# A change to a kernel

A Trainium2 kernel in raw Bass. Each change is traced through the code before it is run; then its result is given, and at the end why.

## The inputs

From the reference program:

~~~python
D_MODEL = 1024
BATCH = 1
SEQ = 256
DEPTH = 2
N_MIXERS = 4
RMS_EPS = 1e-6
LN_EPS = 1e-5
MLA_HEADS = 16
MLA_Q_RANK = 384
MLA_KV_RANK = 256
MLA_NOPE = 64
MLA_ROPE = 32
MLA_V = 64
ROPE_BASE = 10000.0
Q_BLOCK = 128
LRU_WIDTH = D_MODEL
LRU_HEADS = 8
LRU_HEAD_DIM = LRU_WIDTH // LRU_HEADS
CONV_WIDTH = 4
LRU_C = 8.0
POOL_WINDOWS = (2, 4, 8, 16)
POOL_GROUP = D_MODEL // len(POOL_WINDOWS)
GMLP_WIDTH = D_MODEL
GMLP_GROUPS = 4
GMLP_GROUP_DIM = GMLP_WIDTH // GMLP_GROUPS
GMLP_CHUNK = 128
D_FF = 3584
N_EXPERTS = 8
TOP_K = 2
MOE_BLOCK = 256
kernel_name = "hybrid_interleaved_mla_rglru_pool_gmlp_moe"
~~~

The reference program's inputs, by name, type and shape:

~~~text
x: float32 [1, 256, 1024]
positions: int32 [1, 256]
norm_mix: float32 [2, 1024]
norm_ffn: float32 [2, 1024]
norm_final: float32 [1024]
mla_w_in: float32 [1, 1024, 672]
mla_q_norm: float32 [1, 384]
mla_kv_norm: float32 [1, 256]
mla_w_uq: float32 [1, 384, 1536]
mla_w_ukv: float32 [1, 256, 2048]
mla_w_o: float32 [1, 1024, 1024]
lru_w_in: float32 [1, 1024, 2048]
lru_conv_w: float32 [1, 4, 1024]
lru_conv_b: float32 [1, 1024]
lru_w_a: float32 [1, 8, 128, 128]
lru_b_a: float32 [1, 1024]
lru_w_x: float32 [1, 8, 128, 128]
lru_b_x: float32 [1, 1024]
lru_lam: float32 [1, 1024]
lru_w_out: float32 [1, 1024, 1024]
pool_w_grp: float32 [0, 4, 256, 256]
pool_scale: float32 [0, 1024]
gmlp_w_in: float32 [0, 1024, 2048]
gmlp_ln_g: float32 [0, 1024]
gmlp_ln_b: float32 [0, 1024]
gmlp_w_s: float32 [0, 4, 128, 128]
gmlp_b_s: float32 [0, 4, 128]
gmlp_w_out: float32 [0, 1024, 1024]
ffn_w_gate: float32 [1, 1024, 3584]
ffn_w_up: float32 [1, 1024, 3584]
ffn_w_down: float32 [1, 3584, 1024]
moe_w_router: float32 [1, 1024, 8]
moe_w_gate: float32 [1, 8, 1024, 3584]
moe_w_up: float32 [1, 8, 1024, 3584]
moe_w_down: float32 [1, 8, 3584, 1024]
~~~

## The kernel

This version passes the check below. Parts that the changes do not touch are left out, as marked.

~~~python
from contextlib import ExitStack
import numpy as np
import concourse.bass as bass
from concourse import mybir
F32 = mybir.dt.float32
F32R = mybir.dt.float32r
BF16 = mybir.dt.bfloat16
I32 = mybir.dt.int32
ALU = mybir.AluOpType
ACT = mybir.ActivationFunctionType
AX = mybir.AxisListType.X
P = 128
BANK = 512
# ... lines 14 to 16 left out
def trunk(nc, x, positions, norm_mix, norm_ffn, norm_final, mla_w_in, mla_q_norm, mla_kv_norm,
# ... lines 18 to 20 left out
    T, D = x.shape[1], x.shape[2]
    TT, KT = T // P, D // P
# ... lines 23 to 30 left out
    F = ffn_w_gate.shape[2]
    E = moe_w_router.shape[2]
    STEPS = F // BANK
    SLOT_TOKENS = P
    SLOTS = 6
    UNIT = 2048
    CONV = lru_conv_w.shape[1]
    assert T == 256 and D == 1024 and F % BANK == 0 and LAT == 672
    with ExitStack() as ctx:
        def sb(stack, name, shape, dt):
            return stack.enter_context(nc.sbuf_tensor(name, shape, dt))
        def sem(name):
            return ctx.enter_context(nc.semaphore(name))
        raw = sb(ctx, "raw", [P, SLOTS, UNIT], F32)
        w_hi = sb(ctx, "w_hi", [P, SLOTS, UNIT], F32R)
        w_lo = sb(ctx, "w_lo", [P, SLOTS, UNIT], F32R)
        res = sb(ctx, "res", [P, TT, D], F32)
        ident = sb(ctx, "ident", [P, P], F32)
        pos_col = sb(ctx, "pos_col", [P, TT], F32)
        par = sb(ctx, "par", [P, 64], F32)
        inv_freq = sb(ctx, "inv_freq", [P, HALF], F32)
        ang = sb(ctx, "ang", [P, TT, HALF], F32)
        trig = sb(ctx, "trig", [P, 2, TT, HALF], F32)
        sumsq = sb(ctx, "sumsq", [P, 4], F32)
        rstd = sb(ctx, "rstd", [P, 4], F32)
# ... lines 56 to 62 stand in the diff
            xn_mla = sb(s, "xn_mla", [P, TT, D], F32)
            xTh_mla = sb(s, "xTh_mla", [P, KT, T], F32R)
            xTl_mla = sb(s, "xTl_mla", [P, KT, T], F32R)
            q = sb(s, "q", [P, TT, HEADS, QK], F32)
            k = sb(s, "k", [P, TT, HEADS, QK], F32)
            mask = sb(s, "mask", [P, 2 * P], F32)
        with ExitStack() as s:
            gain_ffn = sb(s, "gain_ffn", [P, D], F32)
            xn_ffn = sb(s, "xn_ffn", [P, TT, D], F32)
            xTh_ffn = sb(s, "xTh_ffn", [P, KT, T], F32R)
            xTl_ffn = sb(s, "xTl_ffn", [P, KT, T], F32R)
            hid_f = sb(s, "hid_f", [P, TT, BANK], F32)
            hTh_f = sb(s, "hTh_f", [P, TT, 4, P], F32R)
            hTl_f = sb(s, "hTl_f", [P, TT, 4, P], F32R)
        with ExitStack() as s:
            gain_lru = sb(s, "gain_lru", [P, 2 * D], F32)
            xn_lru = sb(s, "xn_lru", [P, TT, D], F32)
            xTh_lru = sb(s, "xTh_lru", [P, KT, T], F32R)
# ... lines 81 to 89 stand in the diff
            xTh_moe = sb(s, "xTh_moe", [P, KT, T], F32R)
            xTl_moe = sb(s, "xTl_moe", [P, KT, T], F32R)
            xn_hi = sb(s, "xn_hi", [P, TT, D], F32R)
            hid_m = sb(s, "hid_m", [P, BANK], F32)
            hTh_m = sb(s, "hTh_m", [P, 4, P], F32R)
# ... lines 95 to 97 left out
            before = sb(s, "before", [P, P], F32)
# ... lines 99 to 108 left out
            with ExitStack() as s2:
                gain_moe = sb(s2, "gain_moe", [P, D], F32)
                xn_moe = sb(s2, "xn_moe", [P, TT, D], F32)
            with ExitStack() as s2:
                y_hi = sb(s2, "y_hi", [P, D], F32R)
                y_lo = sb(s2, "y_lo", [P, D], F32R)
            with ExitStack() as s2:
                gain_out = sb(s2, "gain_out", [P, D], F32)
                xn_out = sb(s2, "xn_out", [P, TT, D], F32)
        latent = res[:, :, 0:LAT]
# ... lines 119 to 125 left out
        rope_area = res[:, 1, LAT:LAT + HEADS * HALF].rearrange("p (h c) -> p h c", c=HALF)
        qkT = gain_mla.rearrange("p (b n) -> p b n", b=2)
        v = xn_mla
        probs = res[:, 0, 0:6 * P].rearrange("p (b n) -> p b n", b=2)
        probs_T = res[:, 1, 0:6 * P].rearrange("p (b n) -> p b n", b=2)
        att = res[:, 0, 6 * P:8 * P].rearrange("p (a b) -> p a b", b=32)
        mx, nmx, tot, inv = att[:, 0], att[:, 1], att[:, 2], att[:, 3]
        Q_BANKS = [(4, 5, 6), (0, 1, 2)]
# ... lines 134 to 139 stand in the diff
        xn_lo = xTl_moe.rearrange("p k t -> p (k t)").rearrange("p (a d) -> p a d", a=TT)
        landed = [sem(f"landed{n}") for n in range(SLOTS)]
        hi_done = [sem(f"hi_done{n}") for n in range(SLOTS)]
        lo_done = [sem(f"lo_done{n}") for n in range(SLOTS)]
        used = [sem(f"used{n}") for n in range(SLOTS)]
        FFN_BASE = 2
        LRU_BASE = FFN_BASE + STEPS
        MOE_BASE = [LRU_BASE + (13 - s + SLOTS - 1) // SLOTS for s in range(SLOTS)]
        def mla_use(n):
            return n % SLOTS, n // SLOTS + 1
        def lru_use(n):
            return n % SLOTS, LRU_BASE + n // SLOTS + 1
# ... lines 152 to 155 left out
        ffn_added = sem("ffn_added")
        lru_added = sem("lru_added")
        moe_over = sem("moe_over")
        pass_over = sem("pass_over")
        var_ready = sem("var_ready")
        rstd_ready = sem("rstd_ready")
        mult_in = sem("mult_in")
        mult_ready = sem("mult_ready")
        small_in = sem("small_in")
        gain_in = [sem(f"gain_in{n}") for n in range(6)]
# ... lines 166 to 211 left out
        sp_exp = sem("sp_exp")
        sp_in = sem("sp_in")
        xbr_ps = sem("xbr_ps")
        xbr_copied = sem("xbr_copied")
        gate_ps = sem("gate_ps")
        gate_copied = sem("gate_copied")
        xc_ready = sem("xc_ready")
# ... lines 219 to 225 stand in the diff
        gelu_ready = sem("gelu_ready")
        y_ready = sem("y_ready")
        yT_hi = sem("yT_hi")
        yT_lo = sem("yT_lo")
        out_ps = sem("out_ps")
# ... lines 231 to 257 left out
        added = sem("added")
# ... lines 259 to 271 left out
        L_X, L_AX, L_G, L_OUT = 0, 4, 5, 9
# ... lines 273 to 284 left out
        def load(sp, use, src):
# ... lines 286 to 289 left out
            dst = raw[:, s, 0:a * b].rearrange("p (a b) -> p a b", b=b)
            sp.dma_start(dst, src).then_inc(landed[s], 16)
        def split_hi(act, use, width=UNIT):
            s, n = use
            act.wait_ge(landed[s], n * 16)
            if not isinstance(n, int) or n > 1:
                act.wait_ge(used[s], n - 1)
            act.activation(w_hi[:, s, 0:width], raw[:, s, 0:width], ACT.Copy).then_inc(hi_done[s], 1)
        def split_lo(eng, use, width=UNIT):
            s, n = use
            eng.wait_ge(hi_done[s], n)
            eng.tensor_tensor(w_lo[:, s, 0:width], raw[:, s, 0:width], w_hi[:, s, 0:width].bitcast(F32),
                              ALU.subtract).then_inc(lo_done[s], 1)
# ... lines 303 to 305 left out
        def product(pe, out_ap, terms, start=True, stop=True, marks=()):
            marks = dict(marks)
            for n, (sh, sl, mh, ml) in enumerate(terms):
                first, last = start and n == 0, stop and n == len(terms) - 1
                lone = dict(skip_group_check=True) if not (start and stop) else {}
                pe.matmul(out_ap, sh, mh, start=first, stop=False, **lone)
                pe.matmul(out_ap, sh, ml, start=False, stop=False, **lone)
                mm = pe.matmul(out_ap, sl, mh, start=False, stop=last, **lone)
                if n in marks:
                    mm.then_inc(marks[n], 1)
# ... lines 316 to 324 left out
        def xT_high(act, phase, dst):
            for t in range(TT):
                for h in range(2):
                    act.wait_ge(xT_ps, 4 * phase + 2 * t + h + 1)
                    act.activation(dst[:, 4 * h:4 * h + 4, t * P:(t + 1) * P],
                                   psum[:, 2 * t + h].rearrange("p (a b) -> p a b", b=P),
                                   ACT.Copy).then_inc(xT_hi, 1)
        def xT_low(dve, phase, dst, high):
            for t in range(TT):
                for h in range(2):
                    dve.wait_ge(xT_hi, 4 * phase + 2 * t + h + 1)
                    area = (slice(None), slice(4 * h, 4 * h + 4), slice(t * P, (t + 1) * P))
                    dve.tensor_tensor(dst[area], psum[:, 2 * t + h].rearrange("p (a b) -> p a b", b=P),
                                      high[area].bitcast(F32), ALU.subtract).then_inc(xT_lo, 1)
        block = ctx.enter_context(nc.Block())
        @block.sync
        def _(sp):
            for t in range(TT):
                sp.dma_start(res[:, t, :], x[0, t * P:(t + 1) * P, :]).then_inc(x_in[t], 16)
# ... lines 344 to 346 left out
            sp.dma_start(res[:], x[0].rearrange("(t p) d -> p t d", p=P)).then_inc(x_again, 16)
# ... lines 348 to 368 left out
            n_pass = sp.value_load(n_pass_i[0:1, 0:1], min_val=1, max_val=2)
# ... lines 370 to 378 left out
        def _(pool):
            links = [0]
            def link(ins):
                links[0] += 1
                ins.then_inc(pool_link, 1)
                pool.wait_ge(pool_link, links[0])
            def gain(n, dst, src):
                pool.dma_start(dst, src.partition_broadcast(P)).then_inc(gain_in[n], 16)
# ... lines 387 to 412 left out
            pool.dma_start(gain_mla[:, 0:QR], mla_q_norm[0].partition_broadcast(P)).then_inc(gain_in[1], 16)
# ... lines 414 to 448 left out
            with pool.Fori(0, STEPS) as i:
                split_lo(pool, (SLOTS - 1, i + FFN_BASE + 1))
            pool.wait_ge(xn_ready, 2 * TT)
            gain(3, gain_lru[:, 0:D], norm_mix[1])
# ... lines 453 to 458 stand in the diff
            pool.dma_start(wr[:], moe_w_router[0].rearrange("(k p) e -> p k e", p=P)).then_inc(wr_in, 16)
            pool.memset(ones[:], 1.0).then_inc(moe_const, 1)
            pool.memset(before[:], 1.0).then_inc(moe_const, 1)
            pool.wait_ge(moe_const, 2)
# ... lines 463 to 468 left out
            pool.memset(key[:], -1.0).then_inc(moe_const, 1)
            inverse_roots(6)
            pool.wait_ge(plan_ready, 1)
            n_pass = pool.value_load(n_pass_i[0:1, 0:1], min_val=1, max_val=2)
# ... lines 473 to 483 stand in the diff
        @block.scalar
        def _(act):
            def copy(dst, src):
                return act.activation(dst, src, ACT.Copy)
            for n in range(W_IN, W_UQ):
                split_hi(act, mla_use(n), IN_TILES[n][1] * LAT)
            xT_high(act, 0, xTh_mla)
            for n in range(W_UQ, W_UKV):
                split_hi(act, mla_use(n), UQ)
            act.wait_ge(angles, 1)
            act.activation(trig[:], red[:], ACT.Sin).then_inc(trig_ready, 1)
            for t in range(TT):
                for b, (c0, c1) in enumerate([(0, BANK), (BANK, LAT)]):
                    if t == TT - 1 and b == 1:
                        act.wait_ge(used[mla_use(W_UQ - 1)[0]], 1)
                    else:
                        act.wait_ge(lat_ps, 2 * t + b + 1)
                    copy(latent[:, t, c0:c1], psum[:, 4 + 2 * t + b, 0:c1 - c0]).then_inc(lat_ready, 1)
            for n in range(W_UKV, W_O):
                split_hi(act, mla_use(n), UKV)
            for t in range(TT):
                for b, n in enumerate([4, 1]):
# ... lines 506 to 508 left out
            for t in range(TT):
                for b in range(3):
                    if t == TT - 1 and b == 2:
                        act.wait_ge(used[mla_use(W_UKV - 1)[0]], mla_use(W_UKV - 1)[1])
# ... lines 513 to 518 left out
            for t in range(TT):
                for b in (0, 1):
                    act.wait_ge(kv_ps, 4 * t + b + 1)
                    src = psum[:, KV_BANKS[t][b]].rearrange("p (h c) -> p h c", h=4)
                    copy(k[:, t, 4 * b:4 * b + 4, 0:NOPE], src[:, :, 0:NOPE]).then_inc(kv_copied_a, 1)
# ... lines 524 to 527 left out
            def qk_copy(h):
                act.wait_ge(qkT_ps, h + 1)
                copy(qkT[0:QK, h % 2, :], psum[0:QK, h % 2, :]).then_inc(qkT_ready, 1)
            def exps(h):
                act.wait_ge(max_ready, h + 1)
                b = h % 2
                for r, (c0, c1) in enumerate([(0, P), (P, 3 * P)]):
                    act.activation(probs[:, b, c0:c1], probs[:, b, c0:c1], ACT.Exp, scale=SCALE,
                                   bias=nmx[:, 2 * b + r:2 * b + r + 1],
                                   accum_out=tot[:, 2 * b + r:2 * b + r + 1]).then_inc(exp_ready, 1)
            def pT_copy(h):
                act.wait_ge(probsT_ps, h + 1)
                copy(probs_T[:, h % 2, :], psum[:, 4 + h % 2, 0:3 * P]).then_inc(probsT_ready, 1)
            def o_high(g):
                act.wait_ge(o_ps, g + 1)
                copy(xTh_mla[:, g, :], psum[:, 6 + g % 2, 0:T]).then_inc(o_hi, 1)
# ... lines 544 to 552 left out
            xT_high(act, 1, xTh_ffn)
            with act.Fori(0, STEPS) as i:
                for s in range(4):
                    split_hi(act, (s, i + FFN_BASE + 1))
                act.wait_ge(fg_ps, i + 1)
                act.activation(hid_f[:, 0], psum[:, 0], ACT.Tanh, scale=0.5).then_inc(f_tanh, 1)
                for s in range(4, 6):
                    split_hi(act, (s, i + FFN_BASE + 1))
                act.wait_ge(used[1], i + FFN_BASE + 1)
                act.activation(hid_f[:, 1], psum[:, 2], ACT.Tanh, scale=0.5).then_inc(f_tanh, 1)
                for t in range(TT):
                    act.wait_ge(fT_ps, i * TT + t + 1)
# ... lines 565 to 607 stand in the diff
                    act.wait_ge(gate_ps, c // 2 + 1)
# ... lines 609 to 637 stand in the diff
            copy(wr_hi[:], wr[:]).then_inc(wr_hi_s, 1)
            act.wait_ge(top_diff, 1)
            act.activation(rs[:, 3], rs[:, 2], ACT.Exp).then_inc(top_exp, 1)
            act.wait_ge(plan_ready, 1)
            n_pass = act.value_load(n_pass_i[0:1, 0:1], min_val=1, max_val=2)
            def xg_high(n):
                for b in range(2):
                    act.wait_ge(gather_ps, n * 2 + (b - 1))
                    copy(xg_hi[:, 4 * b:4 * b + 4, :],
                         psum[:, 6 + b].rearrange("p (a b) -> p a b", b=P)).then_inc(xg_hi_s, 1)
            def onehot_T_copy(n):
                act.wait_ge(ohT_ps, n)
                copy(onehot_T[:], psum[:, 1, 256:512].rearrange("p (a b) -> p a b", b=P)).then_inc(ohT_ready, 1)
            def use(s, step):
                return s, step + (MOE_BASE[s] + 1)
            def step_work(step, more=True, first=None, last=None):
                if first is not None:
                    act.wait_ge(used[5], use(5, step)[1] - 1)
                    for b in range(2):
                        copy(y_hi[:, b * BANK:(b + 1) * BANK], psum[:, 4 + b]).then_inc(y_hi_s, 1)
                split_hi(act, use(4, step))
                act.wait_ge(mg_ps, step + 1)
                act.activation(hid_m[:, 0:256], psum[:, 0, 0:256], ACT.Tanh, scale=0.5).then_inc(m_tanh, 1)
                split_hi(act, use(5, step))
                act.wait_ge(used[1], use(1, step)[1])
                act.activation(hid_m[:, 256:512], psum[:, 2, 0:256], ACT.Tanh, scale=0.5).then_inc(m_tanh, 1)
                for b in range(2):
                    if b == 1 and more:
                        for s in (0, 1):
                            split_hi(act, use(s, step + 1))
                    act.wait_ge(mT_ps, step * 2 + (b + 1))
                    copy(hTh_m[:, 2 * b:2 * b + 2],
# ... lines 670 to 674 left out
                if more:
                    for s in (2, 3):
                        split_hi(act, use(s, step + 1))
            def expert_work(p, e, more):
                step, count = p * (E * STEPS) + e * STEPS, p * (E + 1) + e
                step_work(step, first=count)
                with act.Fori(1, STEPS - 1) as j:
                    step_work(step + j)
                step_work(step + (STEPS - 1), more=more, last=count)
# ... lines 684 to 697 stand in the diff
            transpose_tokens(pe, 0, xn_mla)
            pe.wait_ge(xT_lo, 4)
            for t in range(TT):
                if t == 1:
# ... lines 702 to 704 left out
                for b, (c0, c1) in enumerate([(0, BANK), (BANK, LAT)]):
                    terms, marks = [], {}
                    last = t == TT - 1 and b == 1
                    for n, (k0, nk) in enumerate(IN_TILES):
# ... lines 709 to 711 left out
                        for a in range(nk):
                            tok = slice(t * P, (t + 1) * P)
                            terms.append((xTh_mla[:, k0 + a, tok], xTl_mla[:, k0 + a, tok],
                                          unit(w_hi, s, LAT)[:, a, c0:c1], unit(w_lo, s, LAT)[:, a, c0:c1]))
                        if last:
                            marks[len(terms) - 1] = used[s]
                    if not last:
                        marks[len(terms) - 1] = lat_ps
                    product(pe, psum[:, 4 + 2 * t + b, 0:c1 - c0], terms, marks=marks)
# ... lines 721 to 828 left out
            with pe.Fori(0, STEPS) as i:
# ... lines 830 to 850 left out
                half_layer(0, 1, 2, {3: used[0], 7: used[1]})
                transpose_hidden(0)
                half_layer(1, 1, 3, {3: used[2], 7: used[3]})
                for s in (4, 5):
                    ready(pe, (s, i + FFN_BASE + 1))
# ... lines 856 to 861 left out
                down(1, 1, {1: used[4], 3: used[5]})
            transpose_tokens(pe, 2, xn_lru)
            pe.wait_ge(xT_lo, 12)
            def channels(first, c, bank, done):
                s, n = lru_use(first + c // 2)
                if c % 2 == 0:
                    ready(pe, (s, n))
                cols = slice((c % 2) * P, (c % 2 + 1) * P)
# ... lines 870 to 894 stand in the diff
            pe.wait_ge(wr_lo_s, 1)
            for t in range(TT):
                tok = slice(t * P, (t + 1) * P)
                product(pe, psum[:, 4 + t, 0:E], [(xTh_moe[:, a, tok], xTl_moe[:, a, tok], wr_hi[:, a], wr_lo[:, a])
# ... lines 899 to 908 left out
            n_pass = pe.value_load(n_pass_i[0:1, 0:1], min_val=1, max_val=2)
            def gather(n):
                pe.wait_ge(onehot_ready, n * 2)
                for b in range(2):
                    for a in range(4):
                        kt = 4 * b + a
                        for t in range(TT):
                            cols = slice(kt * P, (kt + 1) * P)
# ... lines 917 to 924 left out
            def use(s, step):
                return s, step + (MOE_BASE[s] + 1)
            def expert_step(step, first=None, last=None):
# ... lines 928 to 962 left out
                if last is not None:
                    pe.wait_ge(added, last * 4 + 5)
# ... lines 965 to 974 left out
            def combine(count, t):
# ... lines 976 to 979 left out
                else:
                    pe.wait_ge(added, count * 4 + 3)
# ... lines 982 to 986 left out
            with pe.Fori(0, n_pass) as p:
                pe.wait_ge(added, p * (4 * (E + 1)) + 1)
# ... lines 989 to 1004 left out
        def _(dve):
            links = [0]
            var_count = [0]
            def link(ins):
                links[0] += 1
                ins.then_inc(link_s, 1)
                dve.wait_ge(link_s, links[0])
                return ins
            def inverse_rms(n, src, scratch, width, at=0):
# ... lines 1014 to 1018 left out
                dve.sem_inc(var_ready, 1)
                var_count[0] += 1
                dve.wait_ge(rstd_ready, var_count[0])
            def norm(phase, xn, gain, arrived, done=xn_ready):
                inverse_rms(TT, [res[:, t] for t in range(TT)], [xn[:, t] for t in range(TT)], D)
                dve.wait_ge(arrived, 16)
                for t in range(TT):
                    dve.scalar_tensor_tensor(out=xn[:, t], in0=res[:, t], scalar=rstd[:, t:t + 1], in1=gain[:],
                                             op0=ALU.mult, op1=ALU.mult).then_inc(done, 1)
            def rope_angles():
# ... lines 1029 to 1032 left out
                dve.sem_inc(cols_ready, 1)
                dve.tensor_copy(par[:], psum[:, 1, 0:64]).then_inc(cols_ready, 1)
# ... lines 1035 to 1065 left out
            dve.wait_ge(gain_in[1], 16)
            dve.wait_ge(gain_lat, 16)
            for t in range(TT):
                for n, (c0, c1) in enumerate(parts):
                    ins = dve.scalar_tensor_tensor(
# ... lines 1071 to 1075 left out
                    else:
                        ins.then_inc(c_ready, 1)
            for t in range(TT):
                for b, n in enumerate([4, 1]):
                    dve.wait_ge(c_hi_s, 2 * t + b + 1)
                    area = (slice(None), slice(4 * b, 4 * b + n), slice(t * P, (t + 1) * P))
                    dve.tensor_tensor(c_lo[area], psum[:, 2 * t + b, 0:n * P].rearrange("p (a b) -> p a b", b=P),
                                      c_hi[area].bitcast(F32), ALU.subtract).then_inc(c_lo_s, 1)
# ... lines 1084 to 1087 left out
            for t in range(TT):
                for b in (2, 3):
                    if t == TT - 1 and b == 3:
                        dve.wait_ge(used[mla_use(W_O - 1)[0]], mla_use(W_O - 1)[1])
# ... lines 1092 to 1117 left out
            def o_low(g):
                dve.wait_ge(o_hi, g + 1)
                dve.tensor_tensor(xTl_mla[:, g, :], psum[:, 6 + g % 2, 0:T], xTh_mla[:, g, :].bitcast(F32),
                                  ALU.subtract).then_inc(o_lo, 1)
# ... lines 1122 to 1129 left out
            dve.sem_inc(heads_over, 1)
            def add_projection(done, last_use):
                for t in range(TT):
                    for b in range(2):
                        if t == TT - 1 and b == 1:
                            dve.wait_ge(used[last_use[0]], last_use[1])
                        else:
                            dve.wait_ge(done, 2 * t + b + 1)
                        r = res[:, t, b * BANK:(b + 1) * BANK]
                        link(dve.tensor_tensor(r, r, psum[:, 2 * t + b], ALU.add))
            dve.wait_ge(x_again, 16)
            add_projection(proj_ps, mla_use(W_O + 3))
            norm(1, xn_ffn, gain_ffn, gain_in[2])
            xT_low(dve, 1, xTl_ffn, xTh_ffn)
            with dve.Fori(0, STEPS) as i:
                for s in range(5):
                    split_lo(dve, (s, i + FFN_BASE + 1))
                for t in range(TT):
                    dve.wait_ge(f_tanh, i * TT + (t + 1))
                    dve.scalar_tensor_tensor(out=hid_f[:, t], in0=hid_f[:, t], scalar=1.0, in1=psum[:, 2 * t],
                                             op0=ALU.add, op1=ALU.mult).then_inc(f_mid, 1)
                    dve.wait_ge(f_mid, i * TT + (t + 1))
                    if t == 0:
                        dve.wait_ge(fu_ps, i + 1)
                    else:
                        dve.wait_ge(used[3], i + FFN_BASE + 1)
                    dve.scalar_tensor_tensor(out=hid_f[:, t], in0=hid_f[:, t], scalar=0.5, in1=psum[:, 2 * t + 1],
                                             op0=ALU.mult, op1=ALU.mult).then_inc(f_hid, 1)
# ... lines 1158 to 1175 stand in the diff
            dve.wait_ge(sp_exp, 1)
            link(dve.tensor_scalar(sp_t[:, 3], sp_t[:, 0], 2.0, None, ALU.add))
            link(dve.reciprocal(sp_t[:, 3], sp_t[:, 3]))
            link(dve.tensor_tensor(sp_t[:, 3], sp_t[:, 0], sp_t[:, 3], ALU.mult))
            link(dve.tensor_tensor(sp_t[:, 4], sp_t[:, 3], sp_t[:, 3], ALU.mult))
            link(dve.memset(sp_t[:, 5], 0.0))
            for n in range(9, 0, -1):
                link(dve.scalar_tensor_tensor(out=sp_t[:, 5], in0=sp_t[:, 5], scalar=1.0 / (2 * n + 1),
                                              in1=sp_t[:, 4], op0=ALU.add, op1=ALU.mult))
            link(dve.scalar_tensor_tensor(out=sp_t[:, 5], in0=sp_t[:, 5], scalar=1.0, in1=sp_t[:, 3],
                                          op0=ALU.add, op1=ALU.mult))
# ... lines 1187 to 1269 stand in the diff
            dve.wait_ge(xnh_ready, TT)
            for t in range(TT):
                link(dve.tensor_tensor(xn_lo[:, t], xn_moe[:, t], xn_hi[:, t].bitcast(F32), ALU.subtract))
            dve.wait_ge(moe_const, 6)
            def spread(a):
                return a.unsqueeze(2).broadcast_to([P, TT, E])
            def first_of_max(src, top, tmp, hot):
                link(dve.tensor_reduce(top, src, AX, ALU.max))
                link(dve.tensor_tensor(tmp, src, spread(top), ALU.is_equal))
                link(dve.scalar_tensor_tensor(out=tmp, in0=tmp, scalar=-64.0, in1=expert_no[:], op0=ALU.mult,
                                              op1=ALU.add))
# ... lines 1281 to 1283 left out
            link(dve.scalar_tensor_tensor(out=rt[:, 3], in0=rt[:, 2], scalar=-BIG, in1=lg, op0=ALU.mult,
                                          op1=ALU.add))
            first_of_max(rt[:, 3], rs[:, 1], rt[:, 1], rt[:, 4])
            dve.tensor_tensor(rs[:, 2], rs[:, 1], rs[:, 0], ALU.subtract).then_inc(top_diff, 1)
            dve.tensor_tensor(rt[:, 6], rt[:, 2], rt[:, 4], ALU.add).then_inc(mask_ready, 1)
            dve.wait_ge(top_exp, 1)
            link(dve.tensor_scalar(rs[:, 4], rs[:, 3], 1.0, None, ALU.add))
            link(dve.reciprocal(rs[:, 4], rs[:, 4]))
# ... lines 1292 to 1302 left out
            dve.tensor_scalar(n_pass_i[:], rs[0:1, 6, 0:1], float(SLOT_TOKENS), 1.0, ALU.is_gt,
                              ALU.add).then_inc(plan_ready, 1)
            dve.sem_inc(added, 1)
            dve.wait_ge(plan_ready, 1)
            n_pass = dve.value_load(n_pass_i[0:1, 0:1], min_val=1, max_val=2)
# ... lines 1308 to 1311 left out
            def xg_low(n):
                for b in range(2):
                    dve.wait_ge(xg_hi_s, n * 2 + (b - 1))
                    dve.tensor_tensor(xg_lo[:, 4 * b:4 * b + 4, :], psum[:, 6 + b].rearrange("p (a b) -> p a b", b=P),
                                      xg_hi[:, 4 * b:4 * b + 4, :].bitcast(F32), ALU.subtract).then_inc(xg_lo_s, 1)
            def use(s, step):
                return s, step + (MOE_BASE[s] + 1)
            def y_low(n):
                for b in range(2):
                    cols = slice(b * BANK, (b + 1) * BANK)
                    dve.wait_ge(y_hi_s, n * 2 + (b - 1))
                    dve.tensor_tensor(y_lo[:, cols], psum[:, 4 + b], y_hi[:, cols].bitcast(F32),
                                      ALU.subtract).then_inc(y_lo_s, 1)
            def add_results(count, e, t):
                for b in range(2):
                    dve.wait_ge(comb_ps, count * 4 + (2 * t + b + 1))
                    r = res[:, t, b * BANK:(b + 1) * BANK]
                    dve.scalar_tensor_tensor(out=r, in0=psum[:, 6 + b], scalar=gates[:, t, bass.ds(e, 1)],
                                             in1=r, op0=ALU.mult, op1=ALU.add).then_inc(added, 1)
            def step_work(step, more=True, first=None, last=None):
                def silu(f):
                    cols = slice(256 * f, 256 * (f + 1))
                    dve.wait_ge(m_tanh, step * 2 + (f + 1))
                    dve.scalar_tensor_tensor(out=hid_m[:, cols], in0=hid_m[:, cols], scalar=1.0,
                                             in1=psum[:, 2 * f, 0:256], op0=ALU.add, op1=ALU.mult).then_inc(m_mid, 1)
                def times_up(f):
# ... lines 1338 to 1341 left out
                    else:
                        dve.wait_ge(used[3], use(3, step)[1])
# ... lines 1344 to 1346 left out
                def hT_low(f):
                    dve.wait_ge(mT_hi, step * 2 + (f + 1))
                    dve.tensor_tensor(hTl_m[:, 2 * f:2 * f + 2], psum[:, 2 * f, 256:512].rearrange("p (a b) -> p a b", b=P),
                                      hTh_m[:, 2 * f:2 * f + 2].bitcast(F32), ALU.subtract).then_inc(mT_lo, 1)
# ... lines 1351 to 1355 left out
                if first is not None:
                    dve.wait_ge(added, first[0] * 4 + 1)
# ... lines 1358 to 1363 left out
                if more:
                    split_lo(dve, use(0, step + 1))
# ... lines 1366 to 1371 left out
                if more:
                    for s in (2, 3):
                        split_lo(dve, use(s, step + 1))
            def expert_work(p, e, more):
                step, count = p * (E * STEPS) + e * STEPS, p * (E + 1) + e
                step_work(step, first=(count, e))
# ... lines 1378 to 1388 stand in the diff
                y_low(p * (E + 1) + (E + 1))
# ... lines 1390 to 1399 stand in the diff
        "mla_w_uq", "mla_w_ukv", "mla_w_o", "lru_w_in", "lru_conv_w", "lru_conv_b", "lru_w_a", "lru_b_a",
        "lru_w_x", "lru_b_x", "lru_lam", "lru_w_out", "ffn_w_gate", "ffn_w_up", "ffn_w_down", "moe_w_router",
        "moe_w_gate", "moe_w_up", "moe_w_down"]
def kernel(**inputs):
# ... lines 1404 to 1417 left out
~~~

## The check

Each version is built for the chip and then run in the instruction-level simulator with its race detector on. The run must end, and the outputs must be finite and agree with the reference within bounds. A version can fail by a data race, a semaphore race, a deadlock, NaN or inf, wrong values, a read of memory that it has not written, or a refusal by the build. The simulator fills memory that was never written with NaN and refuses most reads of bytes that still belong to an earlier tile. The race detector takes semaphore waits and drains, with what follows from them, as order. Queue order serves between TensorE's matmuls and transposes, except in the row-tile case below; on another engine it does not order a compute instruction's write after an earlier compute instruction's read, whatever the distance. It also counts as data races, when nothing orders them, two engines on one PSUM bank and 32-partition quadrant, reads included; two matmuls from different row tiles of one tiling mode into one bank and quadrant; and two Pool instructions in which different Q7 cores both read or both write the same 16 partitions, the cores being counted from each operand's start partition. A wait on an engine's compute instruction covers its earlier compute instructions. Most reads of SBUF or PSUM bytes last written under another tensor's name are refused, padding included.

## Change 1, to the kernel above

~~~diff
--- before.py
+++ after.py
@@ -56,7 +56,6 @@
         half = sb(ctx, "half", [P, 1], F32)
         zeros = sb(ctx, "zeros", [P, P], BF16)
         n_pass_i = sb(ctx, "n_pass_i", [1, 1], I32)
-        neg_b = sb(ctx, "neg_b", [P, 2 * KT], F32)
         psum = ctx.enter_context(nc.psum_tensor("psum", [P, 8, BANK], F32))
         with ExitStack() as s:
             gain_mla = sb(s, "gain_mla", [P, D], F32)
@@ -81,9 +80,8 @@
             xTl_lru = sb(s, "xTl_lru", [P, KT, T], F32R)
             gate_br = sb(s, "gate_br", [P, KT, T], F32)
             x_br = sb(s, "x_br", [P, KT, CONV - 1 + T], F32)
-            xc = sb(s, "xc", [P, 2, T], F32)
-            xch = sb(s, "xch", [P, T], F32R)
-            xcl = sb(s, "xcl", [P, T], F32R)
+            xch = sb(s, "xch", [P, 2, T], F32R)
+            xcl = sb(s, "xcl", [P, 2, T], F32R)
             a_sq = sb(s, "a_sq", [P, T], F32)
             sp_t = sb(s, "sp_t", [P, 8, KT], F32)
         with ExitStack() as s:
@@ -134,6 +132,7 @@
         KV_BANKS = [(3, 7, 4, 5), (6, 0, 1, 2)]
         decay = gain_lru.rearrange("p (c t) -> p c t", t=T)
         drive = x_br[:, :, CONV - 1:]
+        CB, BA, LAM = 32, 40, 56
         states = xn_lru.rearrange("p a (c t) -> p (a c) t", t=T)
         xg_hi = xTh_moe[:, 0:4, :].rearrange("p a t -> p (a t)").rearrange("p (k t) -> p k t", t=P)
         xg_lo = xTh_moe[:, 4:8, :].rearrange("p a t -> p (a t)").rearrange("p (k t) -> p k t", t=P)
@@ -219,7 +218,7 @@
         xc_hi = sem("xc_hi")
         xc_lo = sem("xc_lo")
         ri_ps = sem("ri_ps")
-        ri_exp = sem("ri_exp")
+        ri_ready = sem("ri_ready")
         log_a = sem("log_a")
         a_ready = sem("a_ready")
         state_ready = sem("state_ready")
@@ -453,6 +452,9 @@
             pool.wait_ge(ffn_added, 1)
             pool.memset(x_br[:, :, 0:CONV - 1], 0.0).then_inc(pads, 1)
             inverse_roots(5)
+            for n in [L_AX] + [L_G + i for i in range(4)] + [L_OUT + i for i in range(4)]:
+                split_lo(pool, lru_use(n))
+            split_lo(pool, (1, MOE_BASE[1] + 1))
             pool.wait_ge(yT_lo, 2)
             pool.wait_ge(lru_added, 1)
             gain(4, gain_moe[:], norm_ffn[1])
@@ -473,11 +475,12 @@
             def pool_use(s, step):
                 return s, step + (MOE_BASE[s] + 1)
             with pool.Fori(0, n_pass) as p:
-                split_lo(pool, pool_use(1, p * (E * STEPS)))
                 with pool.Fori(0, E * STEPS - 1) as j:
                     split_lo(pool, pool_use(5, p * (E * STEPS) + j))
                     split_lo(pool, pool_use(1, p * (E * STEPS) + j + 1))
                 split_lo(pool, pool_use(5, p * (E * STEPS) + (E * STEPS - 1)))
+                with pool.If(n_pass > p + 1):
+                    split_lo(pool, pool_use(1, p * (E * STEPS) + E * STEPS))
             pool.wait_ge(moe_over, 1)
             gain(5, gain_out[:], norm_final)
             inverse_roots(7)
@@ -565,43 +568,33 @@
                     copy(hTh_f[:, t], psum[:, 2 * t].rearrange("p (a b) -> p a b", b=P)).then_inc(fT_hi, 1)
             for n in range(L_X, L_AX):
                 split_hi(act, lru_use(n))
-            xT_high(act, 2, xTh_lru)
+            act.wait_ge(sp_in, 1)
+            act.activation(sp_t[:, 0], sp_t[:, 1], ACT.Exp, scale=-1.0).then_inc(sp_exp, 1)
             s_ax = lru_use(L_AX)
             act.wait_ge(wx_landed, 16)
             split_hi(act, s_ax)
-            act.wait_ge(sp_in, 1)
-            act.activation(sp_t[:, 0], sp_t[:, 1], ACT.Exp, scale=-1.0).then_inc(sp_exp, 1)
+            xT_high(act, 2, xTh_lru)
             split_hi(act, lru_use(L_G))
-            for c in range(KT):
+            def x_copy(c):
                 s, n = lru_use(L_X + c // 2)
                 if c % 2 == 0:
                     act.wait_ge(xbr_ps, c // 2 + 1)
                 else:
                     act.wait_ge(used[s], n)
-                copy(x_br[:, c, CONV - 1:], psum[:, c, 0:T]).then_inc(xbr_copied, 1)
-                if c % 2 == 1 and c < 7:
-                    split_hi(act, lru_use(L_G + 1 + c // 2))
+                copy(x_br[:, c, CONV - 1:], psum[:, c % 2, 0:T]).then_inc(xbr_copied, 1)
             def xc_high(c):
                 act.wait_ge(xc_ready, c + 1)
-                if c > 0:
-                    act.wait_ge(ri_ps, c)
-                copy(xch[:], xc[:, c % 2]).then_inc(xc_hi, 1)
-            def gate_exps(c):
+                if c > 1:
+                    act.wait_ge(ri_ps, c - 1)
+                copy(xch[:, c % 2], states[:, c]).then_inc(xc_hi, 1)
+            def sigmoids(c):
                 if c < KT - 1:
                     act.wait_ge(ri_ps, c + 1)
                 else:
                     act.wait_ge(used[s_ax[0]], s_ax[1])
                 for g, dst in enumerate([decay[:, c], drive[:, c]]):
-                    act.activation(dst, psum[:, c % 4, g * T:(g + 1) * T], ACT.Exp,
-                                   scale=-1.0, bias=neg_b[:, g * KT + c:g * KT + c + 1]).then_inc(ri_exp, 1)
-            def decays(c):
-                act.wait_ge(log_a, c + 1)
-                act.activation(states[:, c], decay[:, c], ACT.Tanh, scale=-1.0).then_inc(a_ready, 1)
-                act.activation(decay[:, c], decay[:, c], ACT.Exp).then_inc(a_ready, 1)
-            def multipliers(h):
-                act.wait_ge(mult_in, 4 * h + 4)
-                act.activation(states[:, 4 * h:4 * h + 4], states[:, 4 * h:4 * h + 4],
-                               ACT.Sqrt).then_inc(mult_ready, 1)
+                    act.activation(dst, psum[:, 2 + c % 2, g * T:(g + 1) * T], ACT.Sigmoid,
+                                   bias=par[:, BA + g * KT + c:BA + g * KT + c + 1]).then_inc(ri_ready, 1)
             def gate_copy(c):
                 s, n = lru_use(L_G + c // 2)
                 if c % 2 == 0:
@@ -609,29 +602,43 @@
                 else:
                     act.wait_ge(used[s], n)
                 copy(gate_br[:, c, :], psum[:, 4 + c % 4, 0:T]).then_inc(gate_copied, 1)
-            xc_high(0)
-            for c in range(KT):
+            SPLITS = {2: L_G + 1, 4: L_G + 2, 6: L_G + 3, 8: L_OUT, 9: L_OUT + 1, 10: L_OUT + 2}
+            for i in range(KT + 3):
+                if i < KT:
+                    x_copy(i)
+                if 0 <= i - 1 < KT:
+                    xc_high(i - 1)
+                if 0 <= i - 3 < KT:
+                    sigmoids(i - 3)
+                if i in SPLITS:
+                    split_hi(act, lru_use(SPLITS[i]))
+            for h in range(2):
+                s4 = slice(4 * h, 4 * h + 4)
+                act.wait_ge(log_a, 4 * h + 4)
+                act.activation(states[:, s4], decay[:, s4], ACT.Tanh, scale=-1.0).then_inc(a_ready, 1)
+                act.activation(decay[:, s4], decay[:, s4], ACT.Exp).then_inc(a_ready, 1)
+            for c in range(4):
                 gate_copy(c)
-                gate_exps(c)
-                if c + 1 < KT:
-                    xc_high(c + 1)
-                if c > 0:
-                    decays(c - 1)
+            for h in range(2):
+                act.wait_ge(mult_in, 4 * h + 4)
+                act.activation(states[:, 4 * h:4 * h + 4], states[:, 4 * h:4 * h + 4],
+                               ACT.Sqrt).then_inc(mult_ready, 1)
+            for c in range(4, KT):
+                gate_copy(c)
                 if c == 5:
-                    multipliers(0)
-                if c == 5:
-                    split_hi(act, lru_use(L_OUT))
-                if c == 6:
-                    split_hi(act, lru_use(L_OUT + 2))
-            decays(KT - 1)
-            multipliers(1)
-            act.activation(gate_br[:], gate_br[:], ACT.Gelu_apprx_tanh).then_inc(gelu_ready, 1)
-            split_hi(act, lru_use(L_OUT + 1))
+                    split_hi(act, lru_use(L_OUT + 3))
+            for h in range(2):
+                act.wait_ge(gate_copied, 4 * h + 4)
+                act.activation(gate_br[:, 4 * h:4 * h + 4], gate_br[:, 4 * h:4 * h + 4],
+                               ACT.Gelu_apprx_tanh).then_inc(gelu_ready, 1)
             for h in range(2):
                 act.wait_ge(y_ready, h + 1)
                 copy(xTh_lru[:, 4 * h:4 * h + 4, :], states[:, 4 * h:4 * h + 4, :]).then_inc(yT_hi, 1)
-            split_hi(act, lru_use(L_OUT + 3))
+            for s in (1, 2):
+                split_hi(act, (s, MOE_BASE[s] + 1))
             xT_high(act, 3, xTh_moe)
+            for s in (0, 3):
+                split_hi(act, (s, MOE_BASE[s] + 1))
             for t in range(TT):
                 copy(xn_hi[:, t], xn_moe[:, t]).then_inc(xnh_ready, 1)
             act.wait_ge(wr_in, 16)
@@ -684,14 +691,15 @@
             with act.Fori(0, n_pass) as p:
                 xg_high(p * (E + 1) + 1)
                 onehot_T_copy(p * (E + 1) + 1)
-                for s in range(4):
-                    split_hi(act, use(s, p * (E * STEPS)))
                 with act.Fori(0, E - 1) as e:
                     expert_work(p, e, True)
                 expert_work(p, E - 1, False)
                 act.wait_ge(used[5], use(5, p * (E * STEPS))[1] + (E * STEPS - 1))
                 for b in range(2):
                     copy(y_hi[:, b * BANK:(b + 1) * BANK], psum[:, 4 + b]).then_inc(y_hi_s, 1)
+                with act.If(n_pass > p + 1):
+                    for s in range(4):
+                        split_hi(act, use(s, p * (E * STEPS) + E * STEPS))
         @block.tensor
         def _(pe):
             pe.wait_ge(const, 1)
@@ -870,25 +878,32 @@
                 product(pe, psum[:, bank, 0:T], [
                     (unit(w_hi, s, 256)[:, a, cols], unit(w_lo, s, 256)[:, a, cols], xTh_lru[:, a], xTl_lru[:, a])
                     for a in range(KT)], marks={KT - 1: done if c % 2 == 0 else used[s]})
-            for c in range(KT):
-                channels(L_X, c, c, xbr_ps)
-            for c in range(KT):
-                if c < 4:
-                    pe.wait_ge(xbr_copied, 4 + c + 1)
-                else:
-                    pe.wait_ge(gate_copied, c - 3)
-                channels(L_G, c, 4 + c % 4, gate_ps)
+            def gates_of(c):
                 s, n = lru_use(L_AX)
                 if c == 0:
                     ready(pe, (s, n))
+                if c >= 2:
+                    pe.wait_ge(ri_ready, 2 * c - 2)
                 pe.wait_ge(xc_lo, c + 1)
                 for g in range(2):
                     wg_hi = unit(w_hi, s, P)[:, g * KT + c]
                     wg_lo = unit(w_lo, s, P)[:, g * KT + c]
-                    product(pe, psum[:, c % 4, g * T:(g + 1) * T], [(wg_hi, wg_lo, xch[:], xcl[:])],
+                    product(pe, psum[:, 2 + c % 2, g * T:(g + 1) * T],
+                            [(wg_hi, wg_lo, xch[:, c % 2], xcl[:, c % 2])],
                             marks={} if g == 0 else {0: ri_ps if c < KT - 1 else used[s]})
+            for i in range(KT + 2):
+                if i < KT:
+                    if i >= 2:
+                        pe.wait_ge(xbr_copied, i - 1)
+                    channels(L_X, i, i % 2, xbr_ps)
+                if i >= 2:
+                    gates_of(i - 2)
+            for c in range(KT):
+                if c >= 4:
+                    pe.wait_ge(gate_copied, c - 3)
+                channels(L_G, c, 4 + c % 4, gate_ps)
             pe.wait_ge(yT_lo, 2)
-            pe.wait_ge(ri_exp, 2 * KT)
+            pe.wait_ge(ri_ready, 2 * KT)
             out_projection(lru_use, L_OUT, xTh_lru, xTl_lru, out_ps)
             transpose_tokens(pe, 3, xn_moe)
             pe.wait_ge(xT_lo, 16)
@@ -1158,18 +1173,8 @@
                     dve.wait_ge(fT_hi, i * TT + (t + 1))
                     dve.tensor_tensor(hTl_f[:, t], psum[:, 2 * t].rearrange("p (a b) -> p a b", b=P),
                                       hTh_f[:, t].bitcast(F32), ALU.subtract).then_inc(fT_lo, 1)
-            dve.wait_ge(used[5], FFN_BASE + STEPS)
-            for t in range(TT):
-                for b in range(2):
-                    r = res[:, t, b * BANK:(b + 1) * BANK]
-                    link(dve.tensor_tensor(r, r, psum[:, 4 + 2 * t + b], ALU.add))
-            dve.sem_inc(ffn_added, 1)
-            norm(2, xn_lru, gain_lru[:, 0:D], gain_in[3])
             for n in range(L_X, L_AX):
                 split_lo(dve, lru_use(n))
-            xT_low(dve, 2, xTl_lru, xTh_lru)
-            CB, BA, LAM = 32, 40, 56
-            link(dve.tensor_scalar(neg_b[:], par[:, BA:BA + 2 * KT], -1.0, None, ALU.mult))
             dve.scalar_tensor_tensor(out=sp_t[:, 1], in0=par[:, LAM:LAM + KT], scalar=-1.0,
                                      in1=par[:, LAM:LAM + KT], op0=ALU.mult, op1=ALU.max).then_inc(sp_in, 1)
             link(dve.tensor_scalar(sp_t[:, 2], par[:, LAM:LAM + KT], -1.0, 0.0, ALU.mult, ALU.max))
@@ -1187,83 +1192,75 @@
             link(dve.scalar_tensor_tensor(out=sp_t[:, 6], in0=sp_t[:, 5], scalar=2.0, in1=sp_t[:, 2],
                                           op0=ALU.mult, op1=ALU.add))
             link(dve.tensor_scalar(sp_t[:, 7], sp_t[:, 6], -8.0, None, ALU.mult))
-            split_lo(dve, lru_use(L_AX))
-            split_lo(dve, lru_use(L_G))
+            dve.wait_ge(used[5], FFN_BASE + STEPS)
+            for t in range(TT):
+                for b in range(2):
+                    r = res[:, t, b * BANK:(b + 1) * BANK]
+                    link(dve.tensor_tensor(r, r, psum[:, 4 + 2 * t + b], ALU.add))
+            dve.sem_inc(ffn_added, 1)
+            norm(2, xn_lru, gain_lru[:, 0:D], gain_in[3])
+            xT_low(dve, 2, xTl_lru, xTh_lru)
             def conv(c):
-                b = c % 2
                 dve.wait_ge(xbr_copied, c + 1)
                 if c == 0:
                     dve.wait_ge(pads, 1)
-                link(dve.tensor_scalar(xc[:, b], x_br[:, c, 0:T], par[:, c:c + 1], par[:, CB + c:CB + c + 1],
+                link(dve.tensor_scalar(states[:, c], x_br[:, c, 0:T], par[:, c:c + 1], par[:, CB + c:CB + c + 1],
                                        ALU.mult, ALU.add))
                 for w in range(1, CONV):
-                    ins = dve.scalar_tensor_tensor(out=xc[:, b], in0=x_br[:, c, w:w + T],
-                                                   scalar=par[:, w * KT + c:w * KT + c + 1], in1=xc[:, b],
+                    ins = dve.scalar_tensor_tensor(out=states[:, c], in0=x_br[:, c, w:w + T],
+                                                   scalar=par[:, w * KT + c:w * KT + c + 1], in1=states[:, c],
                                                    op0=ALU.mult, op1=ALU.add)
                     if w < CONV - 1:
                         link(ins)
                 ins.then_inc(xc_ready, 1)
             def xc_low(c):
                 dve.wait_ge(xc_hi, c + 1)
-                dve.tensor_tensor(xcl[:], xc[:, c % 2], xch[:].bitcast(F32), ALU.subtract).then_inc(xc_lo, 1)
-            def squared_multiplier(c):
-                dve.wait_ge(a_ready, 2 * (c + 1))
+                dve.tensor_tensor(xcl[:, c % 2], states[:, c], xch[:, c % 2].bitcast(F32),
+                                  ALU.subtract).then_inc(xc_lo, 1)
+            def drive_and_log(c):
+                dve.wait_ge(ri_ready, 2 * c + 2)
+                link(dve.tensor_tensor(drive[:, c], drive[:, c], states[:, c], ALU.mult))
+                dve.tensor_scalar(decay[:, c], decay[:, c], sp_t[:, 7, c:c + 1], None,
+                                  ALU.mult).then_inc(log_a, 1)
+            for i in range(KT + 3):
+                if i < KT:
+                    conv(i)
+                if 0 <= i - 1 < KT:
+                    xc_low(i - 1)
+                if 0 <= i - 3 < KT:
+                    drive_and_log(i - 3)
+            for c in range(KT):
+                dve.wait_ge(a_ready, 2 * (c // 4 + 1))
                 link(dve.tensor_tensor(a_sq[:], decay[:, c], decay[:, c], ALU.mult))
                 dve.scalar_tensor_tensor(out=states[:, c], in0=a_sq[:], scalar=1.0, in1=states[:, c],
                                          op0=ALU.add, op1=ALU.mult).then_inc(mult_in, 1)
                 dve.wait_ge(mult_in, c + 1)
-            def scans(h):
+            for h in range(2):
                 s4 = slice(4 * h, 4 * h + 4)
                 dve.wait_ge(mult_ready, h + 1)
                 link(dve.tensor_tensor(drive[:, s4], drive[:, s4], states[:, s4], ALU.mult))
                 for c in range(4 * h, 4 * h + 4):
                     dve.tensor_tensor_scan(states[:, c], decay[:, c], drive[:, c], 0.0, ALU.mult,
                                            ALU.add).then_inc(state_ready, 1)
-            conv(0)
-            xc_low(0)
-            for n in range(1, 4):
-                split_lo(dve, lru_use(L_G + n))
-            for c in range(KT):
-                b = c % 2
-                if c + 1 < KT:
-                    conv(c + 1)
-                for g, dst in enumerate([decay[:, c], drive[:, c]]):
-                    dve.wait_ge(ri_exp, 2 * c + g + 1)
-                    link(dve.tensor_scalar(dst, dst, 1.0, None, ALU.add))
-                    link(dve.reciprocal(dst, dst))
-                    if g == 0:
-                        dve.tensor_scalar(dst, dst, sp_t[:, 7, c:c + 1], None, ALU.mult).then_inc(log_a, 1)
-                link(dve.tensor_tensor(drive[:, c], drive[:, c], xc[:, b], ALU.mult))
-                if c + 1 < KT:
-                    xc_low(c + 1)
-                if c > 0:
-                    squared_multiplier(c - 1)
-                if c == 6:
-                    scans(0)
-                if c == 5:
-                    split_lo(dve, lru_use(L_OUT))
-                if c == 6:
-                    split_lo(dve, lru_use(L_OUT + 2))
-            squared_multiplier(KT - 1)
-            scans(1)
-            dve.wait_ge(state_ready, KT)
-            dve.wait_ge(gelu_ready, 1)
             for h in range(2):
                 s4 = slice(4 * h, 4 * h + 4)
+                dve.wait_ge(state_ready, 4 * h + 4)
+                dve.wait_ge(gelu_ready, h + 1)
                 dve.tensor_tensor(states[:, s4], states[:, s4], gate_br[:, s4], ALU.mult).then_inc(y_ready, 1)
-            split_lo(dve, lru_use(L_OUT + 1))
             for h in range(2):
                 s4 = slice(4 * h, 4 * h + 4)
                 dve.wait_ge(yT_hi, h + 1)
                 dve.tensor_tensor(xTl_lru[:, s4], states[:, s4], xTh_lru[:, s4].bitcast(F32),
                                   ALU.subtract).then_inc(yT_lo, 1)
-            split_lo(dve, lru_use(L_OUT + 3))
+            split_lo(dve, (2, MOE_BASE[2] + 1))
             add_projection(out_ps, lru_use(L_OUT + 3))
             dve.sem_inc(lru_added, 1)
             norm(3, xn_moe, gain_moe, gain_in[4])
             xT_low(dve, 3, xTl_moe, xTh_moe)
             dve.wait_ge(wr_hi_s, 1)
             dve.tensor_tensor(wr_lo[:], wr[:], wr_hi[:].bitcast(F32), ALU.subtract).then_inc(wr_lo_s, 1)
+            for s in (0, 3):
+                split_lo(dve, (s, MOE_BASE[s] + 1))
             dve.wait_ge(logit_ps, TT)
             lg = rt[:, 0]
             link(dve.tensor_copy(lg, psum[:, 4:4 + TT, 0:E]))
@@ -1378,11 +1375,11 @@
                 with dve.Fori(1, STEPS - 1) as j:
                     step_work(step + j)
                 step_work(step + (STEPS - 1), more=more, last=(count, e))
+            dve.sem_inc(pass_over, 1)
             with dve.Fori(0, n_pass) as p:
+                dve.wait_ge(pass_over, p + 1)
                 one_hot(0)
                 xg_low(p * (E + 1) + 1)
-                for s in (0, 2, 3):
-                    split_lo(dve, use(s, p * (E * STEPS)))
                 with dve.Fori(0, E - 1) as e:
                     expert_work(p, e, True)
                 expert_work(p, E - 1, False)
@@ -1390,10 +1387,12 @@
                 dve.wait_ge(added, p * (4 * (E + 1)) + 4 * E + 1)
                 for t in range(TT):
                     add_results(p * (E + 1) + E, E, t)
+                dve.wait_ge(added, p * (4 * (E + 1)) + 4 * (E + 1) + 1)
                 dve.tensor_scalar(key[:, :, 0:E], key[:, :, 0:E], float(-SLOT_TOKENS), None,
                                   ALU.add).then_inc(pass_over, 1)
-                dve.wait_ge(pass_over, p + 1)
-                dve.wait_ge(added, p * (4 * (E + 1)) + 4 * (E + 1) + 1)
+                with dve.If(n_pass > p + 1):
+                    for s in (0, 2, 3):
+                        split_lo(dve, use(s, p * (E * STEPS) + E * STEPS))
             dve.sem_inc(moe_over, 1)
             norm(4, xn_out, gain_out, gain_in[5], out_ready)
 _INS = ["x", "positions", "norm_mix", "norm_ffn", "norm_final", "mla_w_in", "mla_q_norm", "mla_kv_norm",
~~~

### Trace

1. The hunks, in order.
- `neg_b` is removed.
- `xc` is removed; `xch` and `xcl` become `[P, 2, T]`.
- `CB, BA, LAM` move to the outer scope; `ri_exp` becomes `ri_ready`.
- Pool takes `split_lo` of LRU units 4 to 12 and MoE unit (1, 12); the next pass's split goes under `If`.
- ACT: `sp_exp` comes earlier, x copies read banks 0/1, Sigmoid reads banks 2/3, Tanh, Exp, Sqrt and Gelu run in halves, MoE splits come early, `If` is added.
- PE: x channels go to banks 0/1, `gates_of` to banks 2/3, gate channels to banks 4 to 7.
- DVE: the `L_X` splits and the `sp_t` chain move before the FFN add; conv writes `states`; `pass_over` is primed; `If` is added.

2. Constants. `STEPS` = 7, `LRU_BASE` = 9. Units 0 to 5 are slots 0 to 5 at use 10, units 6 to 11 are slots 0 to 5 at use 11, unit 12 is slot 0 at use 12. `MOE_BASE` = [12, 11, 11, 11, 11, 11], which agrees with those last uses.

3. Does the early `sp_t` write land on live FFN bytes? Padding aside, the FFN scope is 4+8+8+8+4+4+4 KiB = 40960 bytes. `sp_t` starts at 5×8192 + 8288 + 2048 + 2048 + 1024 = 54368, beyond it. The LRU total is unchanged (4 KiB of `xc`, `xch`, `xcl` becomes 4 KiB). The early `split_lo` waits `hi_done[s]` ≥ 10, behind ACT's `used[s]` ≥ 9, so TensorE has left those slots.

4. Banks 0/1. Channel i waits `xbr_copied` ≥ i−1: i=2 waits 1 (copy of channel 0, bank 0), i=5 waits 4 (channel 3, bank 1), i=7 waits 6 (channel 5, bank 1). Channels 0 and 1 follow `pe.wait_ge(xT_lo, 12)`. `x_copy` waits `xbr_ps` or `used[s]` ≥ 10 on the channel's last matmul. Each reuse follows its reader.

5. Banks 2/3. `gates_of(c)` waits `ri_ready` ≥ 2c−2: c=2 waits 2, both sigmoids of channel 0; c=7 waits 12, both of channel 5. `sigmoids(c)` waits `ri_ps` ≥ c+1, set on the g=1 product; c=7 waits `used[4]` ≥ 10. Banks 4 to 7 were last read by the linked FFN adds, which precede `norm(2)` and the transposes; c ≥ 4 waits `gate_copied` ≥ c−3. The out projection waits `ri_ready` ≥ 16, which also covers ACT's earlier x copies.

6. `xch`/`xcl`. `xc_high(c)` waits `ri_ps` ≥ c−1, the end of `gates_of(c−2)`: c=2 waits 1, c=7 waits 6. That product waited `xc_lo` ≥ c−1, so DVE's read of that half is over too. `xc_low(c)` writes `xcl` behind `xc_hi` ≥ c+1. Both halves are written under their own names before any read.

7. `states` as conv output. It is `xn_lru`, read by the phase-2 transposes; DVE has waited `xT_hi` ≥ 12, behind `xT_ps` ≥ 12. The sigmoid overwrites `drive[:, c]`, which conv read, behind the chain `xc_ready`, `xc_hi`, `xc_lo`, `ri_ps`. Tanh overwrites `states[:, s4]` after `log_a` ≥ 4h+4; that increment follows the linked drive product, `xc_low`, and DVE's wait on `xc_hi`, so ACT's own earlier read is covered.

8. ACT neighbours. Tanh reads `decay[:, s4]` and the next Exp rewrites it with no wait between. The check's rule gives no queue order for a write after a read on ACT. The pair stood per channel in `decays(c)` in a version that ran the same detector on this straight-line path; the change only widens it to four channels. No printed line orders it, so it stays an open doubt and not a new hazard. Gelu waits `gate_copied` ≥ 4h+4, and Sqrt waits `mult_in` ≥ 4h+4.

9. Can the pipeline lock? PE trip i needs `x_copy(i−2)`, `sigmoids(i−4)` (ACT trip i−1) and `xc_low(i−2)` (DVE trip i−1). ACT trip i needs channel i, `conv(i−1)`, and gates i−3 (PE trip i−1). DVE trip i needs only ACT trip i. The splits need: trip 2 `used[0]` ≥ 10 (channel 1), trip 4 channel 3, trip 6 channel 5, trip 8 channel 7. Trip 9 needs `used[4]` ≥ 10 from `gates_of(7)`, whose inputs come from ACT trip 8 and DVE trip 8. Trip 10 needs `used[5]` ≥ 10 from gate channel 1, which waits on no copy. Unit 12 needs `used[0]` ≥ 11 from gate channel 3. Pool's order 4, 5 … 12, (1, 12) matches ACT's order of `hi_done`. Every need points backward.

10. Later counts. `a_ready` reaches 2 and 4, waited as 2(c//4+1). `mult_ready` and `gelu_ready` reach 2; `state_ready` is waited at 4 and 8. The scan writes `states` after the linked product that read it. `lo_done[0]` steps 10 (DVE), 11 and 12 (Pool), 13 (DVE), each behind a `used` wait, so its increments are ordered.

11. Values. Sigmoid of x+b equals the old 1/(1+exp(−x−b)). The Trainium skill, ScalarE: Activation LUTs, lists Sigmoid with a budget of 40 ULP and warns that a function missing from the active set gives wrong results silently, which the compiler prevents by placing table loads. The bias is an fp32 column of `par`, written long before. The drive is still sigmoid × conv × multiplier.

12. Early MoE splits. (1, 12) and (2, 12) need `used` ≥ 11 from gate channels 5 and 7; (0, 13) and (3, 12) follow `xT_high(act, 3, ...)`, hence the out projection. All four also wait `landed`, now before `plan_ready`. The SP lines that issue these loads are left out, so whether they precede the plan cannot be read. Every unit is split once: the first pass before the loop, the second under `If` at step 56.

13. `pass_over`. The priming increment meets the wait at p=0; the `key` update meets p=1 and is issued after the first wait. `moe_over` follows `added` ≥ 37, so `gain_out` lands after the last combine. `key` lies outside that inner scope. Any other waiter on `pass_over` would be in omitted lines. The Trainium skill does not say whether an engine-level `If` on two registers builds.

14. Weighing. No printed line gives a certain fault. The open doubts, by rank: the unseen SP loads (a hang if they follow the plan), the `If` form at build, the Tanh/Exp pair. The riskiest new access is conv writing `states` and Tanh overwriting it, closed by `act.wait_ge(log_a, 4 * h + 4)`; the bank reuse is closed by `pe.wait_ge(ri_ready, 2 * c - 2)`. The version is expected to pass.

Verdict before the run: it passes the check (chance of passing: 66 in 100).

### Result

The version passed the check.

## Why change 1 passed

A near version failed with a data race:

~~~text
RaceCondition: Single-core race (core 0)
READ(gate_br) without proper synchronization with prior op WRITE(gate_br) which is Activation instruction #245, but this READ is only synchronized with Activation instructions through #242.
Prior Instruction I-875 : ACT Activation wait:S[gate_ps]>=3 out=[dt.float32@gate_br_set+1024:[[2048, 128], [1, 256]]] in=[dt.float32@psum_set+2048:[[4096, 128], [1, 256]], 0, 1, 0] func=ActivationFunctionType.Copy  update:S[gate_copied]++1
[cut]
~~~

From that version to this one:

~~~diff
--- before.py
+++ after.py
@@ -629,4 +629,5 @@
                     split_hi(act, lru_use(L_OUT + 3))
             for h in range(2):
+                act.wait_ge(gate_copied, 4 * h + 4)
                 act.activation(gate_br[:, 4 * h:4 * h + 4], gate_br[:, 4 * h:4 * h + 4],
                                ACT.Gelu_apprx_tanh).then_inc(gelu_ready, 1)
~~~

The easiest break was `gate_br`, where one engine reads what it has just written. `gate_copy(c)` writes `gate_br[:, c, :]` on ACT and increments `gate_copied`; the change moves copies 4 to 7 to just before the in-place Gelu. The rule comes from the message and the check's text: on ACT a read is ordered after the same engine's write only through a wait or an explicit drain, not by queue order. `act.wait_ge(gate_copied, 4 * h + 4)` waits for 4, then 8, all copies of each half.

Without that line the near version raced: READ(gate_br) was synchronized only through #242, while the write was #245, I-875, the Copy behind `gate_ps`>=3. With c // 2 + 1 = 3 and offset 1024 = 4 × 256, that is `gate_copy(4)`. The reader is cut from the message, but the printed code fixes it: channel 4 of `gate_br` is read by the Gelu for h = 1 and by DVE's product, and the latter waits `gelu_ready` ≥ 2, which covers every copy. The reader is the Gelu for h = 1, channels 4 to 7.

The kernel before the change had no such wait. There `multipliers(1)` waited `mult_in` ≥ 8, behind DVE's wait `a_ready` ≥ 16 on `decays(KT - 1)`, which follows every `gate_copy`. The change moved the copies past that chain. The simulator pass settles nothing about the chip (not run).

The trace in hindsight. The forecast was right. Step 8 named the deciding line, "Gelu waits `gate_copied` ≥ 4h+4", but in passing; step 14 ranked `states` as riskier and did not list `gate_br`. Step 9 is false in "DVE trip i needs only ACT trip i": `conv(0)` also waits `pads` ≥ 1 from Pool, which follows `ffn_added` and adds no cycle. Steps 12 and 13 rested on left-out lines, step 3 on unpadded sizes. The pass settles the three open doubts for the check: the SP loads do not hang the early splits, `If(n_pass > p + 1)` builds, and the Tanh/Exp pair on `decay` is not reported. Whether the second pass ran is not shown.

To carry over. When a reordering moves an ACT write closer to an ACT read of the same buffer, list the waits between the two and check that one covers the last write; a chain through another engine that covered it before may now lie ahead of the write.
